# A change to a kernel

A Trainium2 kernel in Tile. Each change is traced through the code before it is run; then its result is given, and at the end why.

## The inputs

From the reference program:

~~~python
D_MODEL = 1024
BATCH = 1
SEQ = 512
DEPTH = 1
MLA_HEADS = 8
MLA_NOPE = 64
MLA_ROPE = 32
MLA_V = 64
MLA_Q_LORA = 512
MLA_KV_LORA = 256
DIL_HEADS = 8
DIL_HEAD_DIM = 64
DIL_PATTERNS = ((128, 1), (512, 4), (2048, 16))
DIL_WIDTH = DIL_HEADS * DIL_HEAD_DIM
MIX_WIDTH = MLA_HEADS * MLA_V + DIL_WIDTH
IN_COLS = MLA_Q_LORA + MLA_KV_LORA + MLA_ROPE + 3 * DIL_WIDTH
SPLITS = (MLA_Q_LORA,
          MLA_Q_LORA + MLA_KV_LORA,
          MLA_Q_LORA + MLA_KV_LORA + MLA_ROPE,
          MLA_Q_LORA + MLA_KV_LORA + MLA_ROPE + DIL_WIDTH,
          MLA_Q_LORA + MLA_KV_LORA + MLA_ROPE + 2 * DIL_WIDTH)
D_FF = 2816
CONV_WIDTH = 3
ROPE_THETA = 10000.0
EPS = 1e-6
Q_BLOCK = 128
NEG_INF = -1e30
DEPTH_2 = 2
MIX_WIDTH_2 = D_MODEL
DA_WIDTH = MIX_WIDTH_2 // 2
SC_WIDTH = MIX_WIDTH_2 // 4
LRU_WIDTH = MIX_WIDTH_2 - DA_WIDTH - SC_WIDTH
DA_HEAD_DIM = 64
DA_HEADS = DA_WIDTH // (2 * DA_HEAD_DIM)
NUM_BUCKETS = 32
MAX_DISTANCE = 128
SUBLN_EPS = 1e-5
SC_KERNEL = 3
def setup_inputs(seed=0):
    out = dict(first_inputs(seed))
    for name, value in second_inputs(seed + 1).items():
        if name != "x":
            out[name + "_2"] = value
    return out
def setup_inputs(seed=0):
    import zlib
    import numpy as np
    out = dict(_drawn_inputs(seed))
    spreads = {}
    factors = {'g_mix_norm': 5.883,
     'g_q_lat': 8.0,
     'g_kv_lat': 3.434,
     'g_mla_q_nope': 8.0,
     'g_mla_q_pe': 8.0,
     'g_mla_k_nope': 8.0,
     'g_mla_k_pe': 8.0,
     'g_dil_q': 8.0,
     'g_dil_k': 8.0,
     'b_conv': 4.054,
     'ffn1_norm_2': 4.244,
     'lam_k1_2': 5.199,
     'lam_k2_2': 8.0,
     'subln_gain_2': 20.081,
     'lru_conv_b_2': 113.392,
     'lru_ba_2': 200.0,
     'lru_bx_2': 200.0,
     'ffn2_norm_2': 6.284,
     'final_norm_2': 20.871,
     'lru_wa_2': 28.008,
     'lru_lambda_2': 25.312,
     'lru_conv_w_2': 8.0,
     'lru_wx_2': 8.0}
    for name, (base, spread) in spreads.items():
        noise = np.random.default_rng([zlib.crc32(name.encode()), seed]).standard_normal(out[name].shape)
        drawn = base * np.exp(spread * noise) if base else spread * noise
        out[name] = __import__('jax').numpy.asarray(drawn.astype(out[name].dtype))
    for name, factor in factors.items():
        out[name] = (out[name] * factor).astype(out[name].dtype)
    return out
~~~

## The kernel

This version passes the check below. Parts that the changes do not touch are left out, as marked.

~~~python
import math
from contextlib import ExitStack
from itertools import chain
import numpy as np
import concourse.bass as bass
import concourse.tile as tile
from concourse import mybir
F32 = mybir.dt.float32
F32R = mybir.dt.float32r
I32 = mybir.dt.int32
AF = mybir.ActivationFunctionType
ALU = mybir.AluOpType
AXX = mybir.AxisListType.X
PSUM = bass.MemoryType.PSUM
DRAM = bass.MemoryType.DRAM
P = 128
T = 512
NB = T // P
# ... lines 19 to 25 stand in the diff
MAGIC = 12582912.0
EPS = 1e-6
PT_KEY = 384
PT_WIDTH = 3 * PT_KEY + T
# ... lines 30 to 35 stand in the diff
def shape_constants():
    q = np.arange(P)[:, None]
    d = q + 384 - np.arange(T)[None, :]
    cnt = ((d >= 0) & (d <= 128)).astype(np.int64) + ((d >= 0) & (d % 4 == 0)) + ((d >= 0) & (d % 16 == 0))
    dil = np.where(cnt > 0, 8.0 * np.log(np.maximum(cnt, 1)), NEG)
    causal = np.where(d >= 0, 0.0, NEG)
    inv = np.concatenate([
        np.power(10000.0, -2.0 * np.arange(32) / 64),
        np.power(10000.0, -2.0 * np.arange(16) / 32),
    ])
    inv = np.broadcast_to(inv[None, :], (P, 48))
    main = np.concatenate([np.eye(P), dil, causal, inv], axis=1).astype(np.float32)
    edges = (1, 2, 3, 4, 5, 6, 7, 8, 9, 10, 11, 12, 13, 14, 15, 16, 19, 21, 24, 27, 31,
             35, 40, 46, 52, 59, 67, 77, 87, 99, 113)
    x = np.arange(640)
    dist = 511 - x
    bucket = np.searchsorted(np.array(edges), np.maximum(dist, 0), side="right")
    onehot = np.zeros((33, 640), np.float32)
# ... lines 54 to 56 left out
    return main, onehot
def two_pi_parts():
# ... lines 59 to 61 left out
    c2 = round(m * 4096) / 4096 * 2.0 ** e
    return c1, c2, rest - c2
class Net:
    def __init__(self, tc, ctx, a):
        self.tc, self.nc, self.a = tc, tc.nc, a
        pool = lambda name, bufs, **k: ctx.enter_context(tc.tile_pool(name=name, bufs=bufs, **k))
# ... lines 68 to 72 left out
        self.tp = pool("tiny", 10)
# ... lines 74 to 79 left out
    def single(self, name="s"):
        return self.sp.tile([P, T], F32R, tag="s", name=name)
    def single32(self, name="s"):
        return self.sp.tile([P, T], F32, tag="s", name=name)
    def ev(self, name="e"):
        return self.ep.tile([P, T], F32, tag="e", name=name)
    def tiny(self, n, name="t"):
        return self.tp.tile([P, n], F32, tag=f"t{n}", name=name)
    def ps_mm(self):
        return self.mmp.tile([P, T], F32, tag="mm", name="pmm")
    def ps_sc(self):
        return self.scp.tile([P, T], F32, tag="sc", name="psc")
    def ps_tr(self):
        return self.trp.tile([P, T], F32, tag="tr", name="ptr")
    def ps_o(self):
        return self.op.tile([P, T], F32, tag="o", name="po")
    def load(self, src, kt, n):
        raw = self.wp.tile([P, RAW], F32, tag="raw", name="raw")
        v = raw[:, :kt * n].rearrange("p (k c) -> p k c", k=kt)
        self.nc.sync.dma_start(out=v, in_=src.rearrange("(k p) c -> p k c", p=P))
        return v
    def piece(self, v):
        nc = self.nc
        _, k, w = v.shape
# ... lines 104 to 116 left out
    def lin_fm(self, src, kt, n, x):
        mm = self.nc.tensor.matmul
        raw = src if isinstance(src, tuple) else (self.load(src, kt, n),)
        w = PIECE // kt // P * P
        for c0 in range(0, n, w):
            hi, lo = self.piece(raw[0][:, :, c0:min(c0 + w, n)])
            for j in range(c0 // P, min(c0 + w, n) // P):
# ... lines 124 to 130 left out
                yield j, ps
    def lin_tm(self, src, kt, n, x):
        mm = self.nc.tensor.matmul
        raw = src if isinstance(src, tuple) else (self.load(src, kt, n),)
        np_ = -(-kt * n // PIECE)
        kp = -(-kt // np_)
        ws = [self.piece(raw[0][:, k0:min(k0 + kp, kt), :]) for k0 in range(0, kt, kp)]
        for tb in range(NB):
            ps = self.ps_mm()
            c = slice(tb * P, tb * P + P)
            for k in range(kt):
                xh, xl = x[k]
                hi, lo = ws[k // kp]
                mm(ps[:, :n], xh[:, c], hi[:, k % kp, :], start=(k == 0), stop=False)
                mm(ps[:, :n], xh[:, c], lo[:, k % kp, :], start=False, stop=False)
                mm(ps[:, :n], xl[:, c], hi[:, k % kp, :], start=False, stop=(k == kt - 1))
            yield tb, ps
    def rpow(self, v, n):
        r = self.tiny(n, "rp")
        self.nc.gpsimd.tensor_tensor(out=r, in0=v, in1=self.neghalf[:, :n], op=ALU.pow)
        return r
    def rstd(self, ss, n, dim, eps=EPS):
        v = self.tiny(n, "var")
        self.nc.vector.tensor_scalar(out=v, in0=ss, scalar1=1.0 / dim, scalar2=eps, op0=ALU.mult, op1=ALU.add)
        return self.rpow(v, n)
    def rstd_compact(self, sums, dim, eps=EPS):
        t = self.ev("rt")
        self.nc.vector.transpose(out=t, in_=sums)
        return self.rstd(t.rearrange("p (b j) -> p b j", j=32)[:, :, 0], 16, dim, eps)
    def rstd_rows(self, sums, dim, eps=EPS):
        nc = self.nc
        rc = self.rstd_compact(sums, dim, eps)
        b = self.ev("rb")
        nc.vector.tensor_copy(out=b.rearrange("p (b j) -> p b j", j=32),
                              in_=rc.unsqueeze(2).to_broadcast([P, 16, 32]))
        R = self.rp.tile([P, T], F32, tag="R", name="R")
        nc.vector.transpose(out=R, in_=b)
        return R, rc
    def rstd_cols(self, rc):
        rcol = self.tiny(NB, "rcol")
# ... lines 171 to 175 left out
    def sums(self, acc, ps=None):
        ps = self.ps_tr() if ps is None else ps
        self.nc.tensor.matmul(ps, self.ones, acc, start=True, stop=True)
        return ps
class Stat:
    def __init__(self, net):
        self.net, self.acc = net, None
    def add(self, src):
        nc = self.net.nc
        if self.acc is None:
            self.acc = self.net.rp.tile([P, T], F32, tag="acc", name="acc", bufs=1)
            nc.scalar.activation(out=self.acc, in_=src, func=AF.Square)
        else:
            sq = self.net.ev("sq")
            nc.scalar.activation(out=sq, in_=src, func=AF.Square)
            nc.vector.tensor_tensor(out=self.acc, in0=self.acc, in1=sq, op=ALU.add)
    def rstd(self, dim):
        return self.net.rstd_rows(self.net.sums(self.acc), dim)
# ... lines 194 to 198 left out
        net, nc = self.net, self.net.nc
# ... lines 200 to 206 left out
def softmax_block(net, mats, i, mask, scale):
# ... lines 208 to 210 left out
    ps = net.ps_sc()
    for j, (l, r) in enumerate(mats):
        nc.tensor.matmul(ps[:, :n], l[:, q], r[:, :n], start=(j == 0), stop=(j == len(mats) - 1))
    z = net.zp.tile([P, T], F32, tag="z", name="z")
    nm, s = net.tiny(1, "nm"), net.tiny(1, "s")
    nc.vector.tensor_tensor_reduce(out=z[:, :n], in0=ps[:, :n], in1=mask[:, T - n:], scale=-scale, scalar=BIG,
                                   op0=ALU.add, op1=ALU.min, accum_out=nm)
    nc.scalar.activation(out=z[:, :n], in_=z[:, :n], func=AF.Exp, scale=-1.0, bias=nm, accum_out=s)
    r = net.tiny(1, "r")
# ... lines 220 to 223 left out
    ps = net.ps_tr()
# ... lines 225 to 233 left out
def new_pt(net):
    return (net.pp.tile([P, PT_WIDTH], F32R, tag="pt", name="pth"),
            net.pp.tile([P, PT_WIDTH], F32R, tag="pt", name="ptl"))
def values(net, passes):
    po = net.ps_o()
    for kb in range(NB):
        pr = passes(kb)
        for j, (l, r) in enumerate(pr):
            net.nc.tensor.matmul(po[:, kb * P:], l, r[:, kb * (PT_KEY + P):kb * PT_KEY + T], start=(kb == 0 and j == 0),
# ... lines 243 to 246 left out
def attention(net, heads):
    n = NB * len(heads)
    zs = {}
    for b in range(n + LAG + VLAG):
        if b == 0:
            heads[0].prepare()
        if b % NB == NB - 1 and b < n - 1:
            heads[b // NB + 1].prepare()
        if b < n:
            zs[b] = heads[b // NB].scores(b % NB)
        c = b - LAG
        if 0 <= c < n:
            h = heads[c // NB]
            if c % NB == 0:
                h.pt = new_pt(net)
            put_pt(net, zs.pop(c), c % NB, *h.pt)
        c -= VLAG
# ... lines 264 to 276 stand in the diff
    def __init__(self, net, prep, mask, scale, v, out, then=None):
        self.net, self.prep, self.mask, self.scale, self.v, self.out = net, prep, mask, scale, v, out
        self.then = then
    def prepare(self):
        self.mats = self.prep()
    def scores(self, i):
        nc = self.net.nc
# ... lines 284 to 290 left out
    def output(self):
        net, nc = self.net, self.net.nc
        pth, ptl = self.pt
        po = values(net, lambda kb: [(self.v(kb), pth), (self.v(kb), ptl)])
        lo = net.ev("ol")
# ... lines 296 to 299 left out
def transposed(net, srcs, rows, dst=None):
    nc = net.nc
    ps = net.ps_tr()
    for tb in range(NB):
# ... lines 304 to 308 left out
VECS = (("c", 8), ("b_ada", 48), ("g_mix_norm", 8), ("g_q_lat", 4), ("g_kv_lat", 2), ("g_ffn_norm", 8),
# ... lines 310 to 316 left out
    net.at, r = {}, 0
    for name, k in VECS:
        net.at[name] = r
        r += k
    net.cols = net.cp.tile([P, r], F32, name="cols")
    nc.scalar.dma_start(out=net.cols, in_=a["vectors"])
    net.ident = net.cp.tile([P, P], F32, name="ident")
    nc.scalar.dma_start(out=net.ident, in_=a["consts"][:, 0:P])
    net.ones = net.cp.tile([P, P], F32, name="ones")
    nc.vector.memset(net.ones, 1.0)
    net.neghalf = net.cp.tile([P, 16], F32, name="neghalf")
    nc.vector.memset(net.neghalf, -0.5)
def load_masks(net, pool):
    kc = pool.tile([P, 2 * T], F32, name="kc")
    net.nc.scalar.dma_start(out=kc, in_=net.a["consts"][:, P:P + 2 * T])
    net.dilm = kc[:, 0:T]
    net.cau = kc[:, T:2 * T]
def col(net, name, j=0, n=1):
    o = net.at[name] + j
    return net.cols[:, o:o + n]
def rope_tables(net, pool, tmp):
    nc, a = net.nc, net.a
    inv = tmp.tile([P, 48], F32, name="inv")
    nc.scalar.dma_start(out=inv, in_=a["consts"][:, P + 2 * T:])
# ... lines 341 to 347 left out
    new = lambda nm: tmp.tile([P, n], F32, name=nm)
    ang, cnt, chi, clo, r, m = (new(x) for x in ("ang", "cnt", "chi", "clo", "red", "msk"))
    v = nc.vector
    for tb in range(NB):
# ... lines 352 to 371 left out
    half = float(np.float32(math.pi / 2))
# ... lines 373 to 382 left out
    def table(name, lo, k, head=None):
# ... lines 384 to 386 left out
        tc_ = pool.tile([P, NB, w], F32, name=name + "_c")
        ts_ = pool.tile([P, NB, 2 * k], F32, name=name + "_s")
# ... lines 389 to 392 left out
        if head is not None:
            e.tensor_copy(out=tc_[:, :, 0:64], in_=bc(g[head], 64))
        e.tensor_tensor(out=tc_[:, :, o:o + k], in0=c, in1=g1, op=ALU.mult)
        e.tensor_tensor(out=tc_[:, :, o + k:o + 2 * k], in0=c, in1=g2, op=ALU.mult)
        e.tensor_tensor(out=ts_[:, :, 0:k], in0=s, in1=g2, op=ALU.mult)
        e.tensor_scalar(out=ts_[:, :, 0:k], in0=ts_[:, :, 0:k], scalar1=-1.0, scalar2=None, op0=ALU.mult)
        e.tensor_tensor(out=ts_[:, :, k:2 * k], in0=s, in1=g1, op=ALU.mult)
        return tc_, ts_
    net.tab = {
        "dq": table("g_dil_q", 0, 32), "dk": table("g_dil_k", 0, 32),
        "mq": table("g_mla_q_pe", 32, 16, "g_mla_q_nope"), "kpe": table("g_mla_k_pe", 32, 16),
    }
    net.g_k_nope = g["g_mla_k_nope"]
def heads(ap, h):
    return ap.rearrange("p (h d) -> p h d", h=h)
def rope_swap(net, ps, tab, h, k, name="sw"):
    t = net.ev(name)
    v = heads(t[:, :h * 2 * k], h)
    for a, b in ((0, k), (k, 0)):
        net.nc.vector.tensor_tensor(out=v[:, :, a:a + k], in0=ps[:, :, b:b + k],
                                    in1=tab[:, a:a + k].unsqueeze(1).to_broadcast([P, h, k]), op=ALU.mult)
    return v
def dil_heads(net, ps, tb, kind, dst, n):
    nc = net.nc
    w = 64 * n
    pv = heads(ps, n)
    sq = net.ev("sq")
    nc.scalar.activation(out=sq[:, :w], in_=ps, func=AF.Square)
    ss = net.tiny(n, "ss")
    nc.vector.tensor_reduce(out=ss, in_=heads(sq[:, :w], n), axis=AXX, op=ALU.add)
    rn = net.rstd(ss, n, 64)
    tc_, ts_ = net.tab[kind]
    t1 = net.ev("t1")
    v1 = heads(t1[:, :w], n)
    nc.vector.tensor_tensor(out=v1, in0=pv, in1=tc_[:, tb, :].unsqueeze(1).to_broadcast([P, n, 64]), op=ALU.mult)
    v2 = rope_swap(net, pv, ts_[:, tb, :], n, 32)
    nc.vector.tensor_tensor(out=v1, in0=v1, in1=v2, op=ALU.add)
    nc.vector.tensor_tensor(out=heads(dst, n), in0=v1, in1=rn.unsqueeze(2).to_broadcast([P, n, 64]), op=ALU.mult)
def modulated(net, k, R, gain, shift):
    nc = net.nc
    t = net.ev("hn")
    nc.vector.scalar_tensor_tensor(out=t, in0=net.xT[:, k, :], scalar=gain, in1=R, op0=ALU.mult, op1=ALU.mult)
    hi, lo = net.single("hh"), net.single("hl")
    nc.scalar.activation(out=hi, in_=t, func=AF.Identity, bias=shift)
# ... lines 437 to 442 stand in the diff
    mod = net.cp.tile([P, 48], F32, name="mod")
    sc = net.cp.tile([P, KD], F32, name="silu_c")
    def ada_load(n, i, k, tile_):
        v = tile_.rearrange("p (k c) -> p k c", k=k)
        src = a["w_ada"][i * P:(i + k) * P, 256 * n:256 * n + 256]
        nc.sync.dma_start(out=v, in_=src.rearrange("(k p) c -> p k c", p=P))
        return v
    def ada_step(acc, v, i):
        for k in range(v.shape[1]):
            s = sc[:, i + k:i + k + 1]
            if i + k == 0:
                nc.vector.tensor_scalar(out=acc, in0=v[:, 0, :], scalar1=s, scalar2=None, op0=ALU.mult)
            else:
                nc.vector.scalar_tensor_tensor(out=acc, in0=v[:, k, :], scalar=s, in1=acc, op0=ALU.mult,
                                               op1=ALU.add)
    def ada_pool(acc, v, new):
        for k in range(KD):
            t = acc if k == 0 else new()
            nc.scalar.activation(out=t, in_=v[:, k, :], func=AF.Copy, scale=sc[:, k:k + 1])
            if k:
                nc.gpsimd.tensor_tensor(out=acc, in0=acc, in1=t, op=ALU.add)
    def ada_done(n, ps):
        nc.vector.tensor_tensor(out=mod[:, 2 * n:2 * n + 2], in0=ps[:, 0:2], in1=col(net, "b_ada", 2 * n, 2),
                                op=ALU.add)
    def ada_sum(n, acc):
        ps = net.ps_tr()
# ... lines 469 to 482 stand in the diff
            wq = [load_wq(0)]
            st = Stat(net)
            for k in range(KD):
                st.add(xT[:, k, :])
            R, _ = st.rstd(1024)
            h = []
            pq = [net.ps_sc(), net.ps_sc(), net.ps_o(), net.ps_mm()]
            for j in range(4):
                acc = [tmp.tile([P, 256], F32, tag=f"acc{i}", name="acc", bufs=2) for i in range(2)]
                ada_step(acc[1], pairs[j][0], 0)
                ada_pool(acc[0], pairs[j][1], lambda: tmp.tile([P, 256], F32, tag="prod", name="prod"))
                ada_sum(4 + j, acc[1])
                ada_sum(j, acc[0])
                if j < 2:
                    pairs.append(load_pair(2 + j))
                if j == 1:
                    wq.append(load_wq(1))
                if j == 1:
                    rope_tables(net, tabp, rtmp)
                g1p = net.tiny(2, "g1p")
# ... lines 503 to 505 left out
                for k in (2 * j, 2 * j + 1):
                    h.append(modulated(net, k, R, g1p[:, k % 2:k % 2 + 1], mod[:, k:k + 1]))
                for tb in range(NB):
                    for k in (2 * j, 2 * j + 1):
                        xh, xl = h[k]
                        c = slice(tb * P, tb * P + P)
                        for i, (l, r) in enumerate(((xh, hi), (xh, lo), (xl, hi))):
# ... lines 513 to 519 stand in the diff
        extra = lambda name: xp.tile([P, T], F32, tag="x", name=name)
# ... lines 521 to 560 stand in the diff
            for tb, ps in net.lin_tm(W[:, 1824 + 256 * g:2080 + 256 * g], KD, 256, h):
                vv = vd[g][tb].rearrange("p (h s d) -> p h s d", h=4, s=2)
                pv = heads(ps[:, :256], 4)
                nc.scalar.activation(out=vv[:, :, 0, :], in_=pv, func=AF.Copy)
                nc.vector.tensor_tensor(out=vv[:, :, 1, :], in0=pv, in1=vv[:, :, 0, :].bitcast(F32),
                                        op=ALU.subtract)
                yield
        def dilated(g):
            hs = []
            for hp in range(2):
                st = {}
                def prep(s, st=st, hp=hp):
                    if s == 0:
                        c0 = g * 256 + hp * P
                        st["q"] = transposed(net, [qd[tb][:, c0:c0 + P] for tb in range(NB)], P)
                        st["k"] = transposed(net, [half(kd[g], tb)[:, hp * P:hp * P + P] for tb in range(NB)], P)
                    r = slice(64 * s, 64 * s + 64)
                    return mats3(*(t[r, :] for t in st["q"] + st["k"]))
                def out(s, st=st, hp=hp):
                    if s == 0:
                        st["y"] = mix[4 + 2 * g + hp] = net.single32("y")
                    return st["y"][64 * s:64 * s + 64, :]
                for s in range(2):
                    hs.append(Head64(net, lambda s=s, prep=prep: prep(s), net.dilm, 0.125,
                                     lambda kb, c=(2 * hp + s) * P: vd[g][kb][:, c:c + P],
                                     lambda s=s, out=out: out(s)))
            return attention(net, hs)
        lat = {}
        def latent(name, c0, nt):
            st, ts = Stat(net), []
            for ci in range(nt // 2):
                for j, ps in net.lin_fm(W[:, (c0 + 2 * ci) * P:(c0 + 2 * ci + 2) * P], KD, 256, h):
                    t = net.single32("lat")
                    nc.scalar.activation(out=t, in_=ps, func=AF.Identity, scale=col(net, name, 2 * ci + j))
                    st.add(ps)
                    ts.append(t)
                    yield
            rc = net.rstd_compact(net.sums(st.acc, net.ps_mm()), nt * P)
            lat[name] = (ts, net.rstd_cols(rc))
        qa = []
        place = lambda pair, hh: pair[hh // 5][:, (hh % 5) * 96:(hh % 5) * 96 + 96]
        tcq, tsq = net.tab["mq"]
        def mla_queries():
            lq, rq = lat["g_q_lat"]
            lq = [net.split(t, "lq") for t in lq]
            qa.extend((net.single32("qa"), net.single32("qb")) for _ in range(NB))
            h0 = 0
            for nh in (3, 3, 2):
                n = nh * 96
                for tb, ps in net.lin_tm(a["w_q_b"][:, h0 * 96:h0 * 96 + n], 4, n, lq):
                    r1 = rq[:, tb:tb + 1]
                    sq = net.ev("sq")
                    nc.scalar.activation(out=sq[:, :n], in_=ps[:, :n], func=AF.Square, scale=r1)
                    ss = net.tiny(9, "ss9")
                    nc.vector.tensor_reduce(out=ss[:, :3 * nh], in_=heads(sq[:, :n], 3 * nh), axis=AXX, op=ALU.add)
                    sv = ss[:, :3 * nh].rearrange("p (h g) -> p h g", g=3)
                    vr = net.tiny(6, "vr6")
                    vv = vr[:, :2 * nh].rearrange("p (h g) -> p h g", g=2)
                    nc.vector.tensor_tensor(out=vv[:, :, 0], in0=sv[:, :, 0], in1=sv[:, :, 1], op=ALU.add)
                    nc.vector.tensor_scalar(out=vv[:, :, 0], in0=vv[:, :, 0], scalar1=1.0 / 64, scalar2=EPS,
                                            op0=ALU.mult, op1=ALU.add)
                    nc.vector.tensor_scalar(out=vv[:, :, 1], in0=sv[:, :, 2], scalar1=1.0 / 32, scalar2=EPS,
                                            op0=ALU.mult, op1=ALU.add)
                    rn = net.tiny(6, "rn6")
                    nc.gpsimd.tensor_tensor(out=rn[:, :2 * nh], in0=vr[:, :2 * nh], in1=net.neghalf[:, :2 * nh],
                                            op=ALU.pow)
                    nc.vector.tensor_scalar(out=rn[:, :2 * nh], in0=rn[:, :2 * nh], scalar1=r1, scalar2=None,
                                            op0=ALU.mult)
                    rv = rn[:, :2 * nh].rearrange("p (h g) -> p h g", g=2)
                    pv = heads(ps[:, :n], nh)
                    t1 = net.ev("t1")
                    v1 = heads(t1[:, :n], nh)
                    nc.vector.tensor_tensor(out=v1, in0=pv, in1=tcq[:, tb, :].unsqueeze(1).to_broadcast([P, nh, 96]),
                                            op=ALU.mult)
                    v2 = rope_swap(net, pv[:, :, 64:96], tsq[:, tb, :], nh, 16)
                    nc.vector.tensor_tensor(out=v1[:, :, 64:96], in0=v1[:, :, 64:96], in1=v2, op=ALU.add)
                    runs = [(x, y) for x, y in ((h0, min(h0 + nh, 5)), (max(h0, 5), h0 + nh)) if y > x]
                    for x, y in runs:
                        d = qa[tb][x // 5][:, (x % 5) * 96:(x % 5 + y - x) * 96]
                        dv = heads(d, y - x)
                        for g, lo_, hi_ in ((0, 0, 64), (1, 64, 96)):
                            nc.gpsimd.tensor_tensor(
                                out=dv[:, :, lo_:hi_], in0=v1[:, x - h0:y - h0, lo_:hi_],
                                in1=rv[:, x - h0:y - h0, g:g + 1].to_broadcast([P, y - x, hi_ - lo_]), op=ALU.mult)
                    yield
                h0 += nh
        ka, vm = [], []
        def mla_keys():
            lkv, rkv = lat["g_kv_lat"]
            lkv = [net.split(t, "lk") for t in lkv]
            ka.extend(extra("ka") for _ in range(NB))
            vm.extend([net.single("vm") for _ in range(2)] for _ in range(NB))
            for ci in range(2):
                for tb, ps in net.lin_tm(a["w_kv_b"][:, ci * T:ci * T + T], 2, T, lkv):
                    r1 = rkv[:, tb:tb + 1]
                    pv = ps.rearrange("p (h s d) -> p h s d", h=4, s=2)
                    vv = vm[tb][ci].rearrange("p (h s d) -> p h s d", h=4, s=2)
                    nc.scalar.activation(out=vv[:, :, 0, :], in_=pv[:, :, 1, :], func=AF.Identity, scale=r1)
                    nc.vector.scalar_tensor_tensor(out=vv[:, :, 1, :], in0=pv[:, :, 1, :], scalar=r1,
                                                   in1=vv[:, :, 0, :].bitcast(F32), op0=ALU.mult, op1=ALU.subtract)
                    sq = net.ev("sq")
                    sv = heads(sq[:, :256], 4)
                    nc.scalar.activation(out=sv, in_=pv[:, :, 0, :], func=AF.Square, scale=r1)
                    ss = net.tiny(4, "ss")
                    nc.vector.tensor_reduce(out=ss, in_=sv, axis=AXX, op=ALU.add)
                    rn = net.rstd(ss, 4, 64)
                    nc.vector.tensor_scalar(out=rn, in0=rn, scalar1=r1, scalar2=None, op0=ALU.mult)
                    t1 = net.ev("t1")
                    v1 = heads(t1[:, :256], 4)
                    nc.vector.tensor_tensor(out=v1, in0=pv[:, :, 0, :],
                                            in1=net.g_k_nope.unsqueeze(1).to_broadcast([P, 4, 64]), op=ALU.mult)
# ... lines 672 to 677 stand in the diff
                st = {}
                def out(s, st=st, hp=hp):
                    if s == 0:
                        st["y"] = mix[hp] = net.single32("y")
                    return st["y"][64 * s:64 * s + 64, :]
                for s in range(2):
                    def prep(hh=2 * hp + s):
                        qh, ql = transposed(net, [place(qa[tb], hh) for tb in range(NB)], 96)
                        kh, kl = transposed(net, [ka[tb][:, hh * 64:hh * 64 + 64] for tb in range(NB)], 64,
                                            ks[hh % 2])
# ... lines 688 to 696 stand in the diff
                    k = 4 * ci + j
                    nc.vector.scalar_tensor_tensor(out=xT[:, k, :], in0=ps, scalar=mod[:, 16 + k:17 + k],
                                                   in1=xT[:, k, :], op0=ALU.mult, op1=ALU.add)
                    if st:
                        st.add(xT[:, k, :])
# ... lines 702 to 710 stand in the diff
            nc.tensor.transpose(ps[:32, tb * P:tb * P + P], kpe[:, tb, :], net.ident)
        for kh, kl in ks:
# ... lines 713 to 721 stand in the diff
    g2p = net.tiny(8, "g2p")
    nc.vector.scalar_tensor_tensor(out=g2p, in0=mod[:, 32:40], scalar=1.0, in1=col(net, "g_ffn_norm", 0, 8),
                                   op0=ALU.add, op1=ALU.mult)
    h = [modulated(net, k, R, g2p[:, k:k + 1], mod[:, 24 + k:25 + k]) for k in range(KD)]
    def conv(ps, t):
        y = net.ev("cv")
        w = lambda i: col(net, "w_conv", i * 44 + t)
        nc.scalar.activation(out=y, in_=ps, func=AF.Identity, scale=w(2), bias=col(net, "b_conv", t))
        nc.vector.scalar_tensor_tensor(out=y[:, 1:], in0=ps[:, :T - 1], scalar=w(1), in1=y[:, 1:], op0=ALU.mult,
                                       op1=ALU.add)
# ... lines 732 to 738 stand in the diff
            nc.scalar.activation(out=y, in_=y, func=AF.Silu)
            gs.append(y)
        out = []
        for j, ps in net.lin_fm(a["w_up"][:, FF + t * P:FF + t * P + 256], KD, 256, h):
            y = conv(ps, NFF + t + j)
            nc.vector.tensor_tensor(out=y, in0=y, in1=gs[j], op=ALU.mult)
            out.append(net.split(y, "u"))
        return out
    nxt = Gained(net, col(net, "ffn1_norm_2", 0, 8))
    def update(k, ps, last):
        nc.vector.scalar_tensor_tensor(out=xT[:, k, :], in0=ps, scalar=mod[:, 40 + k:41 + k], in1=xT[:, k, :],
                                       op0=ALU.mult, op1=ALU.add)
        if last:
# ... lines 752 to 755 left out
def ffn(net, pair, wd, update, last_group=None):
# ... lines 757 to 768 left out
def swiglu_pair(net, x, R, wg, wu):
    nc = net.nc
    def pair(t):
        gs, out = [], []
        for j, ps in net.lin_fm(wg[:, t * P:t * P + 256], KD, 256, x):
            g = net.ev("g")
# ... lines 775 to 778 left out
        for j, ps in net.lin_fm(wu[:, t * P:t * P + 256], KD, 256, x):
# ... lines 780 to 783 left out
def bias_tables(net, keep, pool):
# ... lines 785 to 790 left out
    tb = pool.tile([8, 640], F32, name="tb")
    for c0, c1 in ((0, 512), (512, 640)):
        ps = net.ps_tr()
# ... lines 794 to 799 left out
    M = keep.tile([P, 8, T], F32, name="relm")
    flat = rep[0, 0, :]
    nc.scalar.dma_start(out=M, in_=bass.AP(flat.tensor, flat.offset + 127, [[639, P], [640 * P, 8], [1, T]]))
    return M
def second_block(net, nxt):
    nc, a, tc = net.nc, net.a, net.tc
    xT = net.xT
    with ExitStack() as ctx:
        bp = ctx.enter_context(tc.tile_pool(name="b2", bufs=1))
        tmp = ctx.enter_context(ExitStack())
        tp = tmp.enter_context(tc.tile_pool(name="b2tmp", bufs=1))
# ... lines 811 to 818 left out
        nc.vector.tensor_reduce(out=ls.rearrange("p (m l) -> p m l", l=2),
                                in_=pr.rearrange("p m (l d) -> p m l d", l=2), axis=AXX, op=ALU.add)
# ... lines 821 to 850 left out
        tmp.close()
# ... lines 852 to 857 left out
        for l in range(2):
            x, (R, _) = nxt.x, nxt.rstd(1024)
            pair = swiglu_pair(net, x, R, a["ffn1_gate_2"][l], a["ffn1_up_2"][l])
            nxt = Gained(net, col(net, "mix_norm_2", 8 * l, 8))
            def update(k, ps, last):
                nc.vector.scalar_tensor_tensor(out=xT[:, k, :], in0=ps, scalar=0.5, in1=xT[:, k, :],
                                               op0=ALU.mult, op1=ALU.add)
                if last:
# ... lines 866 to 868 left out
            x, (R, rc) = nxt.x, nxt.rstd(1024)
            with ExitStack() as c2:
                net.pp = c2.enter_context(tc.tile_pool(name=f"pt{l}", bufs=PT_BUFS))
                net.zp = c2.enter_context(tc.tile_pool(name=f"z{l}", bufs=Z_BUFS))
                mix = mixer(net, l, x, R, net.rstd_cols(rc), M, nlam[:, l:l + 1], gsub[:, l:l + 1], sp8, nsp8, wl)
                nxt = Gained(net, col(net, "ffn2_norm_2", 8 * l, 8))
                for ci in range(4):
                    for j, ps in net.lin_fm(a["w_out_2"][l][:, ci * 256:(ci + 1) * 256], KD, 256, mix):
# ... lines 877 to 880 left out
            x, (R, _) = nxt.x, nxt.rstd(1024)
# ... lines 882 to 887 left out
class HeadDiff:
    def __init__(self, net, qk, masks, nlam, v, out):
        self.net, self.qk, self.masks, self.nlam, self.v, self.out = net, qk, masks, nlam, v, out
    def prepare(self):
        pass
    def scores(self, i):
        net, nc = self.net, self.net.nc
# ... lines 895 to 905 left out
    def output(self):
        net, nc = self.net, self.net.nc
# ... lines 908 to 912 left out
        o = net.ev("o")
        nc.scalar.activation(out=o, in_=po, func=AF.Copy)
        sq = net.ev("sq")
        nc.scalar.activation(out=sq, in_=o, func=AF.Square)
        Rh, _ = net.rstd_rows(net.sums(sq), 128, 1e-5)
        self.out(o, Rh)
def mixer(net, l, x, R, rcol, M, nlam, gsub, sp8, nsp8, wl):
    nc = net.nc
    W = net.a["w_in_2"][l]
    mix = [None] * KD
    qk, vs = {}, {}
    def projections(hp):
        for name, c0 in (("q", 0), ("k", 512)):
            for j, ps in net.lin_fm(W[:, c0 + hp * 256:c0 + hp * 256 + 256], KD, 256, x):
                t = net.ev("qk")
# ... lines 928 to 932 left out
                yield
        vh = [net.single("vh") for _ in range(2)]
        vl = [net.single("vl") for _ in range(2)]
        vs[hp] = vh, vl
        for tb, ps in net.lin_tm(W[:, 1024 + hp * 256:1024 + hp * 256 + 256], KD, 256, x):
# ... lines 938 to 942 left out
            yield
# ... lines 944 to 947 left out
            def out(o, Rh, hh=hh):
                nc.vector.scalar_tensor_tensor(out=o, in0=o, scalar=gsub, in1=Rh, op0=ALU.mult, op1=ALU.mult)
                mix[hh] = net.split(o, "y")
# ... lines 951 to 955 left out
    def scaled(c0, name, out):
        for j, ps in net.lin_fm(W[:, c0:c0 + 256], KD, 256, x):
# ... lines 958 to 960 left out
            yield
    def taps(src, wname, nk, j, bias=None):
        y = net.ev("tap")
        w = lambda i: col(net, wname, (l * nk + i) * 2 + j)
        nc.scalar.activation(out=y, in_=src, func=AF.Identity, scale=w(nk - 1), **({} if bias is None else {"bias": bias}))
        for s in range(1, nk):
            nc.vector.scalar_tensor_tensor(out=y[:, s:], in0=src[:, :T - s], scalar=w(nk - 1 - s), in1=y[:, s:],
                                           op0=ALU.mult, op1=ALU.add)
        return y
    def short_conv():
        cs, xs, bs = [], [], []
        yield from scaled(1792, "scc", cs)
        yield from scaled(2048, "scx", xs)
        yield from scaled(1536, "scb", bs)
        for j in range(2):
# ... lines 976 to 979 left out
            yield
    def lru():
        xs, gs, hs = [], [], []
        yield from scaled(2304, "lrx", xs)
        yield from scaled(2560, "lrg", gs)
        for j in range(2):
# ... lines 986 to 988 left out
            for g, bname in enumerate(("lru_ba_2", "lru_bx_2")):
                ps = net.ps_mm()
                nc.tensor.matmul(ps, wl[:, g, 2 * l + j, :], xr, start=True, stop=True)
                t = net.ev("gate")
# ... lines 993 to 995 left out
            av, m2 = net.ev("a"), net.ev("m2")
# ... lines 997 to 1006 left out
            yield
        for j in range(2):
            w = net.ev("gw")
            nc.scalar.activation(out=w, in_=gs[j], func=AF.Square)
# ... lines 1011 to 1016 left out
            yield
    for _ in projections(0):
        pass
    weave(da(0), projections(1), RATES[3])
    weave(da(1), chain(lru(), short_conv()), RATES[4])
    return mix
def final(net, pair, wd):
# ... lines 1024 to 1026 left out
    with net.tc.tile_pool(name="fin", bufs=1) as fp:
# ... lines 1028 to 1030 left out
        def update(k, ps, last):
            nc.vector.scalar_tensor_tensor(out=xT[:, k, :], in0=ps, scalar=0.5, in1=xT[:, k, :],
                                           op0=ALU.mult, op1=ALU.add)
        def last_group(g0, n, us):
            xk = [[net.single32("xk") for _ in range(2)] for _ in range(NB)]
# ... lines 1036 to 1041 left out
            for ci in range(4):
                c = slice(ci * 256, ci * 256 + 256)
                for tb, ps in net.lin_tm(wd[g0 * P:(g0 + n) * P, c], n, 256, us):
# ... lines 1045 to 1047 left out
                    sq = net.ev("sq")
                    nc.scalar.activation(out=sq[:, :256], in_=xc, func=AF.Square,
                                         accum_out=ssq[:, tb, ci:ci + 1])
            for tb in range(NB):
                s = net.tiny(1, "sf")
                nc.vector.tensor_reduce(out=s, in_=ssq[:, tb, :], axis=AXX, op=ALU.add)
                r = net.rstd(s, 1, 1024)
                for hf in range(2):
                    c = slice(hf * T, hf * T + T)
# ... lines 1057 to 1060 left out
def program(tc, a, dump=None):
    with ExitStack() as ctx:
        net = Net(tc, ctx, a)
        net.dump = dump or (lambda name, t: None)
        net.dump.__dict__.update(net=net) if dump else None
        net.xT = net.cp.tile([P, KD, T], F32, name="xT")
        second_block(net, first_block(net))
_SHAPES = {
    "w_ada": (1024, 6144), "w_in": (1024, 2336), "w_q_b": (512, 768), "w_kv_b": (256, 1024), "w_o": (1024, 1024),
    "w_up": (1024, 5632), "w_down": (2816, 1024), "rel_bias_2": (32, 8),
    "ffn1_gate_2": (2, 1024, 2816), "ffn1_up_2": (2, 1024, 2816), "ffn1_down_2": (2, 2816, 1024),
    "w_in_2": (2, 1024, 2816), "w_out_2": (2, 1024, 1024),
    "lam_q1_2": (128,), "lam_k1_2": (128,), "lam_q2_2": (128,), "lam_k2_2": (128,),
    "lru_wa_2": (8, 64, 64), "lru_wx_2": (8, 64, 64),
    "ffn2_gate_2": (2, 1024, 2816), "ffn2_up_2": (2, 1024, 2816), "ffn2_down_2": (2, 2816, 1024),
    "final_norm_2": (1024,),
}
# ... lines 1078 to 1083 stand in the diff
    arrays["gains"] = np.concatenate([np.asarray(inputs[name]).reshape(k) for name, k in GAINS])
    arrays["consts"], arrays["onehot"] = shape_constants()
    return arrays
def kernel(**inputs):
    import concourse.bacc as bacc
    from concourse.bass_utils import run_bass_kernel_spmd
    nc = bacc.Bacc("TRN2", target_bir_lowering=False, num_devices=1)
    arrays, a = {}, {}
    for name, arr in layout(inputs).items():
        arrays[f"in_{name}"] = arr
# ... lines 1094 to 1097 left out
    r = run_bass_kernel_spmd(nc, [arrays], core_ids=[0])
    return r.results[0]["out_0"].reshape(1, 512, 1024)
~~~

## The check

Each version is built for the chip and then run in the instruction-level simulator with its race detector on. The run must end, and the outputs must be finite and agree with the reference within bounds. A version can fail by a data race, a semaphore race, a deadlock, NaN or inf, wrong values, a read of memory that it has not written, or a refusal by the build. The simulator fills memory that was never written with NaN and refuses most reads of bytes that still belong to an earlier tile. Tile gives a tile its slot at its first write; tiles of one tag take their slots in the order in which the code first writes them, while other ready work may be reordered; a deadlock over slots is found when the kernel is built. The race detector takes semaphore waits and drains, with what follows from them, as order. Queue order serves between TensorE's matmuls and transposes, except in the row-tile case below; on another engine it does not order a compute instruction's write after an earlier compute instruction's read, whatever the distance. It also counts as data races, when nothing orders them, two engines on one PSUM bank and 32-partition quadrant, reads included; two matmuls from different row tiles of one tiling mode into one bank and quadrant; and two Pool instructions in which different Q7 cores both read or both write the same 16 partitions, the cores being counted from each operand's start partition. A wait on an engine's compute instruction covers its earlier compute instructions. Most reads of SBUF or PSUM bytes last written under another tensor's name are refused, padding included.

## Change 1, to the kernel above

~~~diff
--- before.py
+++ after.py
@@ -19,7 +19,7 @@
 KD = 8
 NFF = 22
 FF = NFF * P
-RAW = 2048
+RAW = 2304
 PIECE = 1024
 NEG = -1e30
 BIG = 3.0e38
@@ -30,6 +30,8 @@
 PT_BUFS = 3
 Z_BUFS = 3
 LAG = 2
+ADA_BUFS = 2
+ADA_RATES = (0.3, 0.3, 0.6)
 RATES = (1.0, 1.2, 1.0, 1.0, 1.4)
 VLAG = 1
 FF_GROUPS = ((0, 8), (8, 8), (16, 6))
@@ -264,13 +266,17 @@
         if c >= 0 and c % NB == NB - 1:
             heads[c // NB].output()
         yield
-def weave(main, fill, rate):
-    due = 0.0
+def weave(main, fill, rate, side=iter(()), side_rate=0.0):
+    due = more = 0.0
     for _ in main:
         due += rate
+        more += side_rate
         while due >= 1.0:
             next(fill, None)
             due -= 1.0
+        while more >= 1.0:
+            next(side, None)
+            more -= 1.0
     for _ in fill:
         pass
 class Head64:
@@ -437,6 +443,10 @@
     nc.vector.scalar_tensor_tensor(out=lo, in0=t, scalar=shift, in1=hi.bitcast(F32), op0=ALU.add, op1=ALU.subtract)
     return hi, lo
 def first_block(net):
+    with ExitStack() as ctx1:
+        net.ctx1 = ctx1
+        return first_body(net)
+def first_body(net):
     nc, a, tc = net.nc, net.a, net.tc
     xT = net.xT
     W = a["w_in"]
@@ -469,14 +479,27 @@
         for j in range(2):
             nc.tensor.matmul(ps[:, j:j + 1], acc[:, j * P:j * P + P], net.ones[:, 0:1], start=True, stop=True)
         ada_done(n, ps)
+    def ada(chunks, adap):
+        last = None
+        for n in chunks:
+            acc = adap.tile([P, 256], F32, tag="acc", name="adacc")
+            for i in range(0, KD, 2):
+                ada_step(acc, ada_load(n, i, 2, adap.tile([P, T], F32, tag="w", name="wa", bufs=ADA_BUFS)), i)
+                if i == 2 and last:
+                    ada_sum(*last)
+                if i % 4 == 2:
+                    yield
+            last = n, acc
+        ada_sum(*last)
+        yield
     with ExitStack() as c2:
         tabp = c2.enter_context(tc.tile_pool(name="tab", bufs=1))
         load_vectors(net)
         nc.scalar.activation(out=sc, in_=col(net, "c", 0, 8), func=AF.Silu)
         with tc.tile_pool(name="start", bufs=3) as tmp, tc.tile_pool(name="ropetmp", bufs=1) as rtmp:
-            load_pair = lambda j: [ada_load(n, 0, KD, tmp.tile([P, RAW], F32, tag="wa", name="wa"))
+            load_pair = lambda j: [ada_load(n, 0, KD, tmp.tile([P, KD * 256], F32, tag="wa", name="wa"))
                                    for n in (4 + j, j)]
-            load_wq = lambda j: net.load(W[j * 512:j * 512 + 512, 800:1312], 4, T)
+            load_wq = lambda j: net.load(W[j * 512:j * 512 + 512, 768:1280], 4, T)
             pairs = [load_pair(0)]
             nc.sync.dma_start(out=xT, in_=a["x"].rearrange("(k p) t -> p k t", p=P))
             pairs.append(load_pair(1))
@@ -513,7 +536,7 @@
                             nc.tensor.matmul(pq[tb], l[:, c], r[:, k % 2, :], start=(k + i == 0),
                                              stop=(k == KD - 1 and i == 2))
         load_masks(net, tabp)
-        adap = c2.enter_context(tc.tile_pool(name="ada", bufs=2))
+        mods = ada(range(8, 20), c2.enter_context(tc.tile_pool(name="ada", bufs=2)))
         net.pp = c2.enter_context(tc.tile_pool(name="pt", bufs=PT_BUFS))
         net.zp = c2.enter_context(tc.tile_pool(name="z", bufs=Z_BUFS))
         xp = c2.enter_context(tc.tile_pool(name="b1", bufs=NB))
@@ -521,40 +544,27 @@
         qd = [extra("qd") for _ in range(NB)]
         for tb in range(NB):
             dil_heads(net, pq[tb], tb, "dq", qd[tb], 8)
-        def ada(chunks):
-            last = None
-            for n in chunks:
-                acc = adap.tile([P, 256], F32, tag="acc", name="adacc")
-                for i in range(0, KD, 2):
-                    ada_step(acc, ada_load(n, i, 2, adap.tile([P, T], F32, tag="w", name="wa")), i)
-                    if i == 2 and last:
-                        ada_sum(*last)
-                    if i % 4 == 2:
-                        yield
-                last = n, acc
-            ada_sum(*last)
-            yield
         kpe = tabp.tile([P, NB, 32], F32, name="kpe")
-        def rotary_keys():
-            for tb, ps in net.lin_tm(W[:, 768:800], KD, 32, h):
-                pp = ps[:, 0:32]
-                sq, s1 = net.ev("sq"), net.tiny(1, "s1")
-                nc.scalar.activation(out=sq[:, :32], in_=pp, func=AF.Square, accum_out=s1)
-                rn = net.rstd(s1, 1, 32)
-                tc_, ts_ = net.tab["kpe"]
-                t1 = net.ev("t1")
-                nc.vector.tensor_tensor(out=t1[:, :32], in0=pp, in1=tc_[:, tb, :], op=ALU.mult)
-                v2 = rope_swap(net, heads(pp, 1), ts_[:, tb, :], 1, 16)
-                nc.vector.tensor_tensor(out=t1[:, :32], in0=t1[:, :32], in1=v2[:, 0, :], op=ALU.add)
-                nc.vector.tensor_scalar(out=kpe[:, tb, :], in0=t1[:, :32], scalar1=rn, scalar2=None, op0=ALU.mult)
-            yield
+        def rotary_keys(ps, tb):
+            sq, s1 = net.ev("sq"), net.tiny(1, "s1")
+            nc.scalar.activation(out=sq[:, :32], in_=ps, func=AF.Square, accum_out=s1)
+            rn = net.rstd(s1, 1, 32)
+            tc_, ts_ = net.tab["kpe"]
+            t1 = net.ev("t1")
+            nc.vector.tensor_tensor(out=t1[:, :32], in0=ps, in1=tc_[:, tb, :], op=ALU.mult)
+            v2 = rope_swap(net, heads(ps, 1), ts_[:, tb, :], 1, 16)
+            nc.vector.tensor_tensor(out=t1[:, :32], in0=t1[:, :32], in1=v2[:, 0, :], op=ALU.add)
+            nc.vector.tensor_scalar(out=kpe[:, tb, :], in0=t1[:, :32], scalar1=rn, scalar2=None, op0=ALU.mult)
         mix = [None] * KD
         half = lambda t, tb: t[tb // 2][:, (tb % 2) * 256:(tb % 2) * 256 + 256]
         kd, vd = {}, {}
         def dil_keys(g):
             kd[g] = [net.single32("kd") for _ in range(2)]
-            for tb, ps in net.lin_tm(W[:, 1312 + 256 * g:1568 + 256 * g], KD, 256, h):
+            n = 256 + 32 * g
+            for tb, ps in net.lin_tm(W[:, 1280 + 256 * g:1280 + 256 * g + n], KD, n, h):
                 dil_heads(net, ps[:, 0:256], tb, "dk", half(kd[g], tb), 4)
+                if g:
+                    rotary_keys(ps[:, 256:288], tb)
                 yield
         def dil_values(g):
             vd[g] = [net.single("vd") for _ in range(NB)]
@@ -672,6 +682,9 @@
                     nc.gpsimd.tensor_tensor(out=heads(ka[tb][:, ci * 256:ci * 256 + 256], 4), in0=v1,
                                             in1=rn.unsqueeze(2).to_broadcast([P, 4, 64]), op=ALU.mult)
                     yield
+        done = [0]
+        def one_more():
+            done[0] += 1
         def mla(ks):
             hs = []
             for hp in range(4):
@@ -688,9 +701,11 @@
                         return mats3(qh[:96, :], ql[:96, :], kh[:96, :], kl[:96, :])
                     hs.append(Head64(net, prep, net.cau, 96 ** -0.5,
                                      lambda kb, hh=2 * hp + s: vm[kb][hh // 4][:, (hh % 4) * P:(hh % 4) * P + P],
-                                     lambda s=s, out=out: out(s)))
+                                     lambda s=s, out=out: out(s), one_more))
             return attention(net, hs)
-        def project(k0, n, st=None):
+        def project(k0, n, st=None, after=None):
+            while after and not after():
+                yield
             ys = [net.split(y, "y") for y in mix[k0:k0 + n]]
             for ci in range(2):
                 for j, ps in net.lin_fm(a["w_o"][k0 * P:(k0 + n) * P, ci * T:(ci + 1) * T], n, T, ys):
@@ -702,9 +717,8 @@
                     yield
         for s in chain(dil_keys(0), dil_values(0)):
             pass
-        weave(dilated(0), chain(latent("g_q_lat", 0, 4), latent("g_kv_lat", 4, 2), dil_keys(1), dil_values(1),
-                                rotary_keys()), RATES[0])
-        weave(dilated(1), chain(mla_queries(), mla_keys(), ada(range(8, 12))), RATES[1])
+        weave(dilated(0), chain(latent("g_q_lat", 0, 4), latent("g_kv_lat", 4, 2), dil_keys(1), dil_values(1)), RATES[0], mods, ADA_RATES[0])
+        weave(dilated(1), chain(mla_queries(), mla_keys()), RATES[1], mods, ADA_RATES[1])
         ks = [(net.single("kh"), net.single("kl")) for _ in range(2)]
         ps = net.ps_tr()
         for tb in range(NB):
@@ -713,9 +727,11 @@
             nc.scalar.activation(out=kh[64:96, :], in_=ps[0:32, :], func=AF.Copy)
             nc.vector.tensor_tensor(out=kl[64:96, :], in0=ps[0:32, :], in1=kh[64:96, :].bitcast(F32),
                                     op=ALU.subtract)
-        weave(mla(ks), chain(project(4, 4), ada(range(12, 20)), project(0, 2)), RATES[2])
+        weave(mla(ks), chain(project(4, 4), project(0, 2, after=lambda: done[0] >= 4)), RATES[2], mods, ADA_RATES[2])
+        for _ in mods:
+            pass
         st = Stat(net)
-        for s in chain(project(2, 2, st), ada(range(20, 24))):
+        for _ in project(2, 2, st):
             pass
         net.dump("xmix", xT)
     R, _ = st.rstd(1024)
@@ -732,7 +748,9 @@
         nc.vector.scalar_tensor_tensor(out=y[:, 2:], in0=ps[:, :T - 2], scalar=w(0), in1=y[:, 2:], op0=ALU.mult,
                                        op1=ALU.add)
         return y
+    mods = ada(range(20, 24), net.ctx1.enter_context(tc.tile_pool(name="ada2", bufs=2)))
     def pair(t):
+        next(mods, None)
         gs = []
         for j, ps in net.lin_fm(a["w_up"][:, t * P:t * P + 256], KD, 256, h):
             y = conv(ps, t + j)
@@ -1078,6 +1096,9 @@
 def layout(inputs):
     arrays = {name: np.ascontiguousarray(inputs[name]).reshape(shape) for name, shape in _SHAPES.items()}
     arrays["x"] = np.ascontiguousarray(np.asarray(inputs["x"]).reshape(T, 1024).T)
+    w = arrays["w_in"]
+    arrays["w_in"] = np.ascontiguousarray(
+        np.concatenate([w[:, :768], w[:, 800:1824], w[:, 768:800], w[:, 1824:]], axis=1))
     arrays["positions"] = np.ascontiguousarray(np.asarray(inputs["positions"]).reshape(NB, P).T)
     arrays["vectors"] = np.ascontiguousarray(
         np.concatenate([np.asarray(inputs[name]).reshape(k, P) for name, k in VECS], axis=0).T)
~~~

### Trace

1. Hunks in order.
 - RAW 2048 to 2304: the "raw" slots grow by 1 KiB each.
 - ADA_BUFS and ADA_RATES are added; `weave` gains a `side` generator.
 - `first_body` is wrapped in a context `net.ctx1`.
 - `ada` moves up and takes a pool; the start tile becomes `KD * 256`; the query load becomes columns 768:1280.
 - `mods = ada(range(8, 20), ...)` uses pool "ada", tags "acc" and "w".
 - `rotary_keys` becomes a per-block function; `dil_keys(1)` takes 288 columns.
 - `one_more` counts finished MLA heads; `project` gains `after`.
 - The three weaves use `mods` as side work and drain it afterwards.
 - Chunks 20 to 23 move into the FFN, one `next(mods, None)` per `pair(t)`, pool "ada2".
 - `layout` permutes the columns of `w_in`.

2. Do the columns agree? The new order is old 0:768, old 800:1824 at 768:1792, old 768:800 at 1792:1824, and the rest unchanged. Queries (old 800:1312) are now 768:1280. Keys g=0 read 1280:1536, which is old 1312:1568. Keys g=1 read 1536:1824, which is old 1568:1824 followed by the 32 rotary columns. Values still start at 1824, and the latent reads end at 768. All of it matches, and `ps[:, 256:288]` is indeed the rotary part.

3. Does a 288-column load fit? `kt * n` is 8*288 = 2304, exactly RAW. One PSUM output of 288 fp32 takes 1152 bytes, inside a 2 KiB bank. The start tile stays at 2048 elements, as `ada_load(n, 0, KD, ...)` needs.

4. How many pieces are live in `lin_tm`? `np_ = -(-2304 // 1024)` = 3, and `kp` = 3, so the k ranges are 0:3, 3:6, 6:8, the largest being 3*288 = 864 elements, within PIECE. Three hi/lo pairs are held across all four `tb` passes; the other printed calls make at most two (1152 elements for the queries, 2048 for dilated keys). Whether the piece pool has slots for three pairs depends on left-out lines 68 to 79 and 104 to 116. This stays open as a deadlock risk and is not counted as a fault.

5. Is `rotary_keys` sound? VectorE takes `ps` as its one PSUM input with tables in SBUF. `kpe[:, tb, :]` is written for tb 0..3 inside `dil_keys(1)`, which the first weave's `for _ in fill` exhausts. The transposes that read `kpe` come after the second weave. `kpe` is therefore whole when read.

6. Are gate columns 16..23 written before `project(4, 4)` reads them? `ada` yields at i=2 and i=6, twice a chunk, and sums chunk n at i=2 of the next chunk. For `range(8, 20)` chunk 8 is summed on call 3, 9 on call 5, 10 on call 7 and 11 on call 9. `dilated` has 4 heads, so n=16 and 16+2+1 = 19 iterations. 19*0.3 = 5.7 gives 5 calls in each of the two weaves, hence 10 in all. Call 9 falls inside the second weave, one call to spare. `mod[:, 16:24]` is complete before the third weave.

7. Are columns 24..39 ready? The third weave has 32+3 = 35 iterations at 0.6, so 21 calls. 25 are needed in total and 10 are done, and `for _ in mods: pass` takes any remainder. `g2p` reads 32:40 and `modulated` reads 24+k afterwards. That closes.

8. Can `project(0, 2, after=...)` spin for ever or read an unset `mix`? It yields until `done[0] >= 4`, with heads 0..3 giving `mix[0]` and `mix[1]`, and `ys` is formed after that loop. Heads finish one by one during `mla(ks)`, so `done` reaches 8 before the final fill loop, given that `output` calls `then`. That call is in left-out lines 296 to 299. `project(4, 4)` reads `mix[4:8]`, finished by the dilated weaves.

9. Pool lifetimes: is "ada2" legal? It is entered on `net.ctx1` after the `c2` block has closed and is released when `first_block` returns. It takes two "acc" slots of 1 KiB and two "w" slots of 2 KiB, 6 KiB per partition, after the larger pools of `c2` were released. The space total cannot be formed from the printed lines.

10. Are gate columns 40..47 written before the FFN update reads them? The reader is `scalar=mod[:, 40 + k:41 + k]` in `update(k, ps, last)`, for k = 0..7. The writer is `ada_done`, `mod[:, 2 * n:2 * n + 2]`, for n = 20..23. Before the change `chain(project(2, 2, st), ada(range(20, 24)))` wrote them all before the FFN. Now they advance only by `next(mods, None)` at the head of `pair(t)`.
 - call 1: chunk 20, i=0,2
 - call 2: chunk 20, i=4,6
 - call 3: chunk 21 begun, chunk 20 summed, columns 40,41 written
 - call 4: chunk 21 finished, no sum
 - call 5: columns 42,43
 - call 7: columns 44,45
 - call 9: columns 46,47, by the last `ada_sum(*last)`

11. How many calls precede the first update? `FF_GROUPS = ((0, 8), (8, 8), (16, 6))` and `pair(t)` covers two row tiles, so the groups make 4, 4 and 3 calls, 11 in all. The body of `ffn` is in left-out lines 757 to 768. The printed interface shows the grouping: `update` adds into `xT` with a `last` flag, and `last_group(g0, n, us)` receives a single group's `us`. A group's down-projection therefore follows its own pairs. After group 0 there are 4 calls, so only columns 40,41 exist when `update` runs for k = 2..7. Even with group 1's pairs traced ahead there are 8 calls, and 46,47 are still missing. Only all eleven pairs before any update would be safe, and that does not fit a per-group `last`.

12. Can anything else fill those columns or hold the reader back? `mods` was rebound to the new generator; no printed line drains it before the FFN, and the left-out lines predate that generator. Tile takes dependencies from the order in which code is traced, so a write traced later becomes a write after that read, not its source. `mod` is a tile of the constant pool `cp`, and no printed line clears it. The bytes at columns 42..47 were never written and hold the simulator's NaN fill. VectorE reads them as its scalar.

13. Weighing: the first certain fault is `update` reading `mod[:, 42:43]` and later columns before any write, on every schedule. The three-piece slot question of step 4 would stop the build earlier, but its lines are left out. The forecast is a failure by a read of never-written memory; the same event could be reported as NaN on the way.

Verdict before the run: it reads memory that it has not written, or goes out of bounds (chance of passing: 10 in 100).

### Result

The version read memory that it had not written, or went out of bounds.

~~~text
RuntimeError: Attempt to read data for sbuf tensor mod_91 (id: 7) accessed memory that's uninitialized
~~~

## Trying a fix

Step 10 found this fault: `mod_91` is the tile `mod`, and the bytes are those behind `mod[:, 40 + k:41 + k]`. A repair must trace the rest of chunks 20 to 23 before that read; a drain inside `update` holds whatever the grouping in the left-out `ffn`.

~~~diff
--- before.py
+++ after.py
@@ -765,4 +765,6 @@
     nxt = Gained(net, col(net, "ffn1_norm_2", 0, 8))
     def update(k, ps, last):
+        for _ in mods:
+            pass
         nc.vector.scalar_tensor_tensor(out=xT[:, k, :], in0=ps, scalar=mod[:, 40 + k:41 + k], in1=xT[:, k, :],
                                        op0=ALU.mult, op1=ALU.add)
~~~

The first `update` exhausts `mods`, so all four `ada_done` writes precede its read in the trace and Tile orders them; later calls find it empty. The drain adds no tile: "ada2" keeps its slots, and each `ps_tr` tile is consumed at once while the projection's `ps` waits in its own pool. The build has already accepted the three pieces of step 4. What remains is a race or wrong value past the point where the first run stopped, which seems unlikely. Chance of passing: 82 in 100.

The patched version passed the check.

The pass confirms that draining `mods` before the read supplies every column of the gate, and it cures the fault; the patched version was not run on a chip. The hunk gives up part of the spreading: chunks not yet done at the first `update` are traced there together instead of one `next(mods, None)` per pair. More calls per `pair(t)` could also serve, but how many are enough rests on the left-out `ffn`.

## Why change 1 failed

The rule comes from the code: a column must be written, in traced order, before the line that reads it, because Tile takes its dependencies from that order. In the kernel above, `chain(project(2, 2, st), ada(range(20, 24)))` finished all four chunks before the FFN was traced.

A chip would be harmed too (not run): the update would scale by whatever bytes lay in those columns.

The trace in hindsight. Step 10 decided it; its call table holds.

Step 11 is false in "Only all eleven pairs before any update would be safe": call 9 writes the last columns, so nine pairs suffice. Its "After group 0 there are 4 calls, so only columns 40,41 exist" rests on the left-out `ffn`. Hence "columns 42..47" in step 12 and `mod[:, 42:43]` as the first bad read in step 13 are guesses too: the message names no column, and the patched version, which drains everything before the first read, does not tell which it was.

The patched version keeps the three pieces of step 4, so that deadlock doubt is settled, as is the space in step 9. Step 8 also rested on left-out lines.

Step 7 is off by one in "so 21 calls": in floating point `more` is just below 1.0 after iteration 35, so the third weave makes 20 calls. Only 15 were still needed after the first 10, so its conclusion stands.

To carry over. When a producer is turned into a generator advanced by another loop, count the calls up to the write of each column, the late sum included, and compare them with the calls traced before the first read of that column.
